# A change to a kernel

A Trainium2 kernel in Tile for eight cores. Each change is traced through the code before it is run; then its result is given, and at the end why.

## The inputs

From the reference program:

~~~python
D_MODEL = 2048
BATCH = 1
SEQ = 1024
DEPTH = 2
CHUNK = 64
Q_BLOCK = 128
N_A_LAYERS = DEPTH // 2
N_B_LAYERS = DEPTH - N_A_LAYERS
MLA_HEADS = 16
MLA_NOPE = 128
MLA_ROPE = 64
MLA_V = 128
Q_RANK = 512
KV_RANK = 512
MLA_WIDTH = MLA_HEADS * MLA_V
MLA_IN = Q_RANK + KV_RANK + MLA_ROPE + MLA_WIDTH
ROPE_THETA = 10000.0
SW_HEADS = 32
SW_KV_HEADS = 4
SW_HEAD_DIM = 64
SW_WIDTH = SW_HEADS * SW_HEAD_DIM
WINDOW = 128
WIN_CHUNKS = WINDOW // CHUNK
ALIBI_MAX_EXP = 8.0
EPS = 1e-6
NEG = -1e30
kernel_name = "yoco_mla_swa_sink_hybrid"
_drawn_inputs = setup_float32
def setup_float32(seed: int = 0) -> dict:
    key = jax.random.key(0)
    ks = jax.random.split(key, 24)
    f32 = jnp.float32
    def w(k, shape, fan_in):
        return jax.random.normal(k, shape, f32) * (fan_in ** -0.5)
    def gain(k, shape):
        return 1.0 + 0.02 * jax.random.normal(k, shape, f32)
    nA, nB = N_A_LAYERS, N_B_LAYERS
    return {
        "x": jax.random.normal(ks[0], (BATCH, SEQ, D_MODEL), f32),
        "a_norm_g": gain(ks[1], (nA, D_MODEL)),
        "a_w_in": w(ks[2], (nA, D_MODEL, MLA_IN), D_MODEL),
        "a_q_norm_g": gain(ks[3], (nA, Q_RANK)),
        "a_w_uq": w(ks[4], (nA, Q_RANK, MLA_HEADS * (MLA_NOPE + MLA_ROPE)), Q_RANK),
        "a_kv_norm_g": gain(ks[5], (nA, KV_RANK)),
        "a_w_ukv": w(ks[6], (nA, KV_RANK, MLA_HEADS * (MLA_NOPE + MLA_V)), KV_RANK),
        "a_qn_g": gain(ks[7], (nA, MLA_NOPE)),
        "a_qr_g": gain(ks[8], (nA, MLA_ROPE)),
        "a_kn_g": gain(ks[9], (nA, MLA_NOPE)),
        "a_kr_g": gain(ks[10], (nA, MLA_ROPE)),
        "a_w_o": w(ks[11], (nA, MLA_WIDTH, D_MODEL), MLA_WIDTH),
        "kv_norm_g": gain(ks[12], (D_MODEL,)),
        "w_kv": w(ks[13], (D_MODEL, 2 * SW_KV_HEADS * SW_HEAD_DIM), D_MODEL),
        "k_norm_g": gain(ks[14], (SW_HEAD_DIM,)),
        "b_norm_g": gain(ks[15], (nB, D_MODEL)),
        "b_w_in": w(ks[16], (nB, D_MODEL, 2 * SW_WIDTH), D_MODEL),
        "b_q_norm_g": gain(ks[17], (nB, SW_HEAD_DIM)),
        "b_sinks": 0.5 * jax.random.normal(ks[18], (nB, SW_HEADS), f32),
        "b_w_o": w(ks[19], (nB, SW_WIDTH, D_MODEL), SW_WIDTH),
    }
def setup_float32(seed=0):
    import zlib
    import numpy as np
    out = dict(_drawn_inputs(seed))
    spreads = {}
    factors = {'a_norm_g': 8.0,
     'a_q_norm_g': 8.0,
     'a_kv_norm_g': 8.0,
     'a_qn_g': 8.0,
     'a_qr_g': 8.0,
     'a_kn_g': 8.0,
     'a_kr_g': 8.0,
     'kv_norm_g': 8.0,
     'k_norm_g': 8.0,
     'b_norm_g': 8.0,
     'b_q_norm_g': 8.0,
     'b_sinks': 5.718}
    for name, (base, spread) in spreads.items():
        noise = np.random.default_rng([zlib.crc32(name.encode()), seed]).standard_normal(out[name].shape)
        drawn = base * np.exp(spread * noise) if base else spread * noise
        out[name] = __import__('jax').numpy.asarray(drawn.astype(out[name].dtype))
    for name, factor in factors.items():
        out[name] = (out[name] * factor).astype(out[name].dtype)
    return out
def setup_inputs():
    return {k: jnp.asarray(v).astype(jnp.bfloat16) for k, v in setup_float32(0).items()}
~~~

## The kernel

This version passes the check below. Parts that the changes do not touch are left out, as marked.

~~~python
import numpy as np
import concourse.bass as bass
import concourse.tile as tile
from concourse import mybir
ALL8 = ("core_a", "core_b", "hbm")
GROUPS = [list(range(8))]
F32 = mybir.dt.float32
F16 = mybir.dt.float16
BF16 = mybir.dt.bfloat16
AF = mybir.ActivationFunctionType
ALU = mybir.AluOpType
AX = mybir.AxisListType
# ... lines 13 to 20 left out
def _tables():
# ... lines 22 to 38 left out
    nsl = np.broadcast_to(-slopes.reshape(8, 1, 4), (8, 128, 4)).copy()
# ... lines 40 to 44 left out
def kernel(tc, ins, outs):
# ... lines 46 to 65 left out
    from contextlib import ExitStack
    from concourse.replica_groups import get_cc_xor_peer_info
    incs = [sum(bin(get_cc_xor_peer_info(c * 8 + r, r).peer_dma_mask).count("1") for r in range(1, 8)) for c in range(16)]
    st = ExitStack()
    with st:
        wpool = st.enter_context(tc.sbuf_pool(name="wp", bufs=10))
        cp = st.enter_context(tc.sbuf_pool(name="cp", bufs=1))
        sa = st.enter_context(ExitStack())
        A = sa.enter_context(tc.sbuf_pool(name="A", bufs=1))
        ps_mm = st.enter_context(tc.psum_pool(name="ps_mm", bufs=2))
        ps_tr = st.enter_context(tc.psum_pool(name="ps_tr", bufs=2))
        PEONLY = {mybir.EngineType.PE}
        PAD = {mybir.EngineType.PE, mybir.EngineType.Activation, mybir.EngineType.DVE, mybir.EngineType.Pool}
        def hold(load, after):
            if after is not None:
# ... lines 81 to 83 left out
        def wload(srcs, after=None, hfs=(0, 1)):
# ... lines 85 to 99 left out
        def wat(tiles, dt=BF16):
            return lambda kt: (tiles[kt // 8][:] if dt is BF16 else tiles[kt // 8][:].bitcast(dt))[:, kt % 8, :]
# ... lines 102 to 163 left out
        def silu_gm(pool, psum, n, fs=None):
            gm = pool.tile([128, n], F32, name="gm")
            if fs is None:
                nc.vector.tensor_scalar_max(out=gm[:], in0=psum, scalar1=-40.0)
            else:
                nc.vector.tensor_scalar(out=gm[:], in0=psum, scalar1=fs, scalar2=-40.0, op0=ALU.mult, op1=ALU.max)
            return gm
        def silu_act(pool, gm, n, dst, eng=None):
            e = pool.tile([128, n], F32, name="ge", bufs=1)
            nc.scalar.activation(out=e[:], in_=gm[:], func=AF.Exp, scale=-1.0)
            nc.scalar.activation(out=e[:], in_=e[:], func=AF.Ln, bias=one[:], scale=1.0)
            nc.scalar.activation(out=e[:], in_=e[:], func=AF.Exp, scale=-1.0)
            (eng or nc.gpsimd).tensor_tensor(out=dst, in0=gm[:], in1=e[:], op=ALU.mult)
# ... lines 177 to 182 left out
        cc = st.enter_context(
            tc.collective(replica_groups=GROUPS, shared_outs=[kv_all[:], q_all[:], o_rcv[:]], sems=15)
        )
        with tc.sbuf_pool(name="A2", bufs=2) as A2, tc.psum_pool(name="psS", bufs=2) as psS:
# ... lines 187 to 197 left out
            def cnorm(p, g, name):
# ... lines 199 to 206 left out
                for b in range(2):
                    sl = slice(b * 256, b * 256 + 256)
                    nc.scalar.copy(out=hl[:, 0, sl], in_=cg[:, sl])
# ... lines 210 to 213 left out
            def ctrans(hl, dst, v):
# ... lines 215 to 217 left out
                if v == 0:
                    nc.scalar.copy(out=dst[:, 0:512], in_=pt[:])
# ... lines 220 to 238 left out
                pt = ps_tr.tile([128, 4, 128], BF16, name="pt", tag="tr")
# ... lines 240 to 251 left out
            with tc.manual_schedule(engines=PAD):
                wz = A.tile([128, 512], BF16, name="wz")
                nc.vector.memset(wz[:], 0.0)
                pz = ps_mm.tile([128, 512], F32, name="pmm", tag="mm")
# ... lines 256 to 260 left out
                pkv = ps_mm.tile([128, 512], F32, name="pmm", tag="mm")
                pkr = ps_mm.tile([128, 512], F32, name="pmm", tag="mm")
# ... lines 263 to 273 left out
                nc.vector.tensor_reduce(out=ssx[:], in_=ssx4[:], axis=AX.X, op=ALU.add)
                nc.vector.tensor_scalar(out=epsr[:], in0=ssx[:], scalar1=EPS / 2048, scalar2=EPS * EPS, op0=ALU.mult, op1=ALU.add)
# ... lines 276 to 280 left out
                hl = cnorm(pkv, g_ckv, "kv")
                pcq = ps_mm.tile([128, 512], F32, name="pmm", tag="mm")
                latent_mm(pcq, w_cq, 512, 0, 3)
                ptk = ps_tr.tile([128, 128], F16, name="ptk", tag="tr")
                nc.tensor.transpose(out=ptk[:], in_=krh[:], identity=id16[:])
                nc.scalar.copy(out=kv_my[:, 1024:1152], in_=ptk[:])
                latent_mm(pcq, w_cq, 512, 3, 4)
                ctrans(hl, kv_my, 0)
                latent_mm(pcq, w_cq, 512, 4, 5)
                ctrans(hl, kv_my, 1)
                xr = A.tile([128, 2048], F16, name="xr", tag="osnd")
                nc.vector.tensor_scalar_mul(out=xr[:], in0=xb[:], scalar1=rx[:])
                latent_mm(pcq, w_cq, 512, 5, 16)
                hlq = cnorm(pcq, g_cq, "q")
                h16 = A.tile([128, 16, 128], F16, name="h16", tag="hh")
                px = psS.tile([128, 16, 128], F16, name="px", tag="S0", bufs=1)
                for kt in range(16):
                    nc.tensor.transpose(out=px[:, kt, :], in_=xr[:, kt * 128 : kt * 128 + 128], identity=id16[:])
            gates, sgb, pgs = {}, {}, {}
            def gate_load(b, after):
                t = wpool.tile([128, 16, 256], BF16, name="w", tag="w")
                for q in range(2):
                    ld = nc.sync.dma_start(
                        out=t[:, q * 8 : q * 8 + 8, :],
                        in_=w_in[q * 1024 : q * 1024 + 1024, 1088 + b * 256 : 1344 + b * 256].rearrange("(k p) n -> p k n", p=128),
                    )
                    hold(ld, after)
                gates[b] = t
            inc = cc.remote_dma_broadcast_einops(kv_all[:], kv_my[:], remote_sem=cc.sems[0], repeat="R p f -> S p R f")
            cc.wait_inc(cc.sems[0], inc, acquire=[kv_all[:]])
            kv_trig = cc.last_trigger
            hold(nc.sync.dma_start(out=w_uq_t[:], in_=w_uq.rearrange("(k p) n -> p k n", p=128)), kv_trig)
            def gate(b, k0=0, k1=16):
                if k0 == 0:
                    pgs[b] = ps_mm.tile([128, 512], F32, name="pmm", tag="mm")
# ... lines 316 to 324 stand in the diff
                for j in range(2):
                    nc.tensor.transpose(out=pt[:, j, :], in_=sgb[b][:, j * 128 : j * 128 + 128], identity=id16[:])
                nc.scalar.copy(out=sgT[:, b * 2 : b * 2 + 2, :], in_=pt[:])
            KT = A.tile([128, 4, 1024], F16, name="KT")
            V = A.tile([128, 8, 256], F16, name="V", tag="lv")
            o_snd = A.tile([128, 8, 256], F16, name="o_snd", tag="osnd")
            R, QTs, Ss, Os, PTs = {}, {}, {}, {}, {}
            PK, PQ, KS = {}, {}, {}
            def projK(t):
                pk = ps_mm.tile([128, 512], F32, name="pmm", tag="mm")
                for v in range(2):
                    for k in range(4):
                        nc.tensor.matmul(
                            pk[:, 0:256],
                            kv_all[:, t, (v * 4 + k) * 128 : (v * 4 + k + 1) * 128],
                            w_ukv_t[:, k, :].rearrange("p (h c) -> p h c", h=2)[:, :, 0:128],
                            start=(v + k == 0), stop=(v == 1 and k == 3),
                        )
                for k in range(4):
                    nc.tensor.matmul(
                        pk[:, 256:512],
                        kv_all[:, t, k * 128 : (k + 1) * 128],
                        w_ukv_t[:, k, :].rearrange("p (h c) -> p h c", h=2)[:, :, 128:256],
                        start=(k == 0), stop=(k == 3),
                    )
                PK[t] = pk
            def projQ(t):
                pq = ps_mm.tile([128, 512], F32, name="pmm", tag="mm")
                for v in range(2):
                    for k in range(4):
                        nc.tensor.matmul(
                            pq[:, 0:384],
                            q_all[:, t, (v * 4 + k) * 128 : (v * 4 + k + 1) * 128],
                            w_uq_t[:, k, :],
                            start=(v + k == 0), stop=(v == 1 and k == 3),
                        )
                PQ[t] = pq
            def normK_act(t):
                pk = PK[t]
                sk = A2.tile([128, 2], F32, name="sk")
                for h in range(2):
                    nc.scalar.activation(out=junk[:, 0:128], in_=pk[:, h * 128 : h * 128 + 128], func=AF.Square, accum_out=sk[:, h : h + 1])
                rk = rsqrt(A2, sk[:], 2, 1.0 / 128, "rk")
                ks = A2.tile([128, 4, 128], F16, name="ks", bufs=3)
# ... lines 369 to 371 left out
            def normK_dve(t):
                pk = PK.pop(t)
# ... lines 374 to 382 left out
            def normQ(t, rope=None):
                rope = rope or nc.gpsimd
                pq = PQ.pop(t)
                sq = A2.tile([128, 4], F32, name="sqs")
# ... lines 387 to 391 left out
                rq = rsqrt(A2, sq[:], 4, 1.0 / 128, "rq")
                qs = A2.tile([128, 2, 128], F16, name="qs")
                qr = A2.tile([128, 2, 64], F32, name="qr")
                for h in range(2):
                    nc.vector.scalar_tensor_tensor(
                        out=qr[:, h, :], in0=pq[:, h * 192 + 128 : h * 192 + 192], scalar=rq[:, 2 + h : 3 + h], in1=gqr[:], op0=ALU.mult, op1=ALU.mult
                    )
                for h in range(2):
                    nc.vector.scalar_tensor_tensor(
                        out=qs[:, h, :], in0=pq[:, h * 192 : h * 192 + 128], scalar=rq[:, h : 1 + h], in1=gqk[:], op0=ALU.mult, op1=ALU.mult
                    )
                qa = A2.tile([128, 2, 64], F32, name="qa")
                qb = A2.tile([128, 2, 64], F32, name="qb")
                cb = lambda lo, hi: cs_t[:, t, lo:hi].unsqueeze(1).to_broadcast([128, 2, hi - lo])
                rope.tensor_tensor(out=qb[:, :, 0:32], in0=qr[:, :, 32:64], in1=cb(64, 96), op=ALU.mult)
                rope.tensor_tensor(out=qb[:, :, 32:64], in0=qr[:, :, 0:32], in1=cb(96, 128), op=ALU.mult)
                rope.tensor_tensor(out=qa[:], in0=qr[:], in1=cb(0, 64), op=ALU.mult)
                qrd = A2.tile([128, 2, 2, 64], F16, name="qrd")
                for d in range(2):
                    rope.tensor_tensor(out=qrd[:, :, d, :], in0=qa[:], in1=qb[:], op=ALU.add)
                R[t] = (qs, qrd)
            def transK(t):
                ks, _ = KS.pop(t)
                pt = ps_tr.tile([128, 512], F16, name="ptk4", tag="tr")
                for j in range(4):
                    nc.tensor.transpose(out=pt[:, j * 128 : j * 128 + 128], in_=ks[:, j, :], identity=id16[:])
                nc.vector.tensor_copy(out=KT[:, :, t * 128 : t * 128 + 128], in_=pt[:].rearrange("p (a b) -> p a b", a=4))
            def transQ(t):
                qs, qrd = R.pop(t)
                pt = ps_tr.tile([128, 512], F16, name="ptq4", tag="tr")
                for h in range(2):
                    nc.tensor.transpose(out=pt[:, h * 128 : h * 128 + 128], in_=qs[:, h, :], identity=id16[:])
                for h in range(2):
                    nc.tensor.transpose(out=pt[:, 256 + h * 128 : 384 + h * 128], in_=qrd[:, h, :, :].rearrange("p a b -> p (a b)"), identity=id16[:])
                QT = A2.tile([128, 4, 128], F16, name="QT")
                nc.scalar.copy(out=QT[:].rearrange("p a b -> p (a b)"), in_=pt[:])
                QTs[t] = QT
# ... lines 429 to 441 stand in the diff
            units = [(t, h) for t in range(6) for h in range(2)] + [(6, 0), (7, 0), (6, 1), (7, 1)]
            slot = {u: i % 2 for i, u in enumerate(units)}
            def scores(t, h):
                QT = QTs[t]
                nk = (t + 1) * 128
                S = psS.tile([128, 1024], F32, name="S", tag="S%d" % slot[t, h], bufs=1)
                for k0 in range(0, nk, 512):
                    k1 = min(nk, k0 + 512)
                    last = k1 == nk
                    nc.tensor.matmul(S[:, k0:k1], QT[:, h, :], KT[:, h, k0:k1], start=True, stop=False)
                    nc.tensor.matmul(S[:, k0:k1], QT[:, h, :], KT[:, 2 + h, k0:k1], start=False, stop=False)
                    nc.tensor.matmul(S[:, k0:k1], QT[:, 2 + h, :], kv_all[:, k0 // 128 : k1 // 128, 1024:1152], start=False, stop=not last)
                    if last:
                        nc.tensor.matmul(S[:, nk - 128 : nk], m1, m2, start=False, stop=True)
                nm = A2.tile([128, 1], F32, name="nm%d" % slot[t, h])
                nc.vector.tensor_reduce(out=nm[:], in_=S[:, 0:nk], axis=AX.X, op=ALU.max, negate=True)
                Ss[t, h] = (S, nm)
            def smax(t, h):
                S, nm = Ss[t, h]
                nk = (t + 1) * 128
                P = A2.tile([128, 1024], F16, name="P%d" % slot[t, h], bufs=1)
                l = A2.tile([128, 1], F32, name="l%d" % slot[t, h])
                nc.scalar.activation(out=P[:, 0:nk], in_=S[:, 0:nk], func=AF.Exp, bias=nm[:], accum_out=l[:])
                Ss[t, h] = (S, P, l)
            def ptrans(t, h):
                S, P, l = Ss[t, h]
                nk = (t + 1) * 128
                pt = ps_tr.tile([128, 1024], F16, name="ptp", tag="tr")
                for j in range(t + 1):
                    nc.tensor.transpose(out=pt[:, j * 128 : j * 128 + 128], in_=P[:, j * 128 : j * 128 + 128], identity=id16[:])
                PT = A2.tile([128, 1024], F16, name="PT%d" % slot[t, h], bufs=1)
                nc.vector.tensor_copy(out=PT[:, 0:nk], in_=pt[:, 0:nk])
                rl = A2.tile([128, 1], F32, name="rl%d" % slot[t, h])
                nc.vector.reciprocal(out=rl[:], in_=l[:])
                PTs[t, h] = (PT, rl)
            def pv(t, h):
                S, P, l = Ss.pop((t, h))
                PT, rl = PTs.pop((t, h))
                po = ps_tr.tile([128, 128], F32, name="po", tag="tr")
                for j in range(t + 1):
                    nc.tensor.matmul(po[:], PT[:, j * 128 : j * 128 + 128], V[:, j, h * 128 : h * 128 + 128], start=(j == 0), stop=(j == t))
                if h == 0:
                    Os[t] = A2.tile([128, 256], F16, name="ob", bufs=3)
                nc.scalar.activation(out=Os[t][:, h * 128 : h * 128 + 128], in_=po[:], func=AF.Copy, scale=rl[:])
            def otr(t):
                o = Os.pop(t)
# ... lines 488 to 505 left out
            with tc.manual_schedule(engines=PAD):
# ... lines 507 to 559 left out
                gate_act(0)
                for t in range(5):
# ... lines 562 to 571 left out
                    else:
                        gate_act(t)
# ... lines 574 to 584 left out
                    if t == 0:
                        gate_tr(0)
                        gate(1)
                        gate_act(1)
                    if t == 1:
                        gate_tr(1)
                    if t == 2:
                        gate(2)
                        gate_act(2)
# ... lines 594 to 601 left out
                transQ(7)
                smax(6, 0)
                wkv_scale(0, 4)
                pv(5, 0)
                gate_act(5)
                scores(7, 0)
                ptrans(5, 1)
                otr(4)
                gate_tr(4)
                wkv_scale(4, 8)
                pv(5, 1)
                smax(7, 0)
                scores(6, 1)
                ptrans(6, 0)
                gate(6)
                smax(6, 1)
                wkv_scale(8, 12)
                pv(6, 0)
                otr(5)
                gate_act(6)
                scores(7, 1)
                ptrans(7, 0)
                wkv_scale(12, 16)
                gate_tr(5)
                pv(7, 0)
                smax(7, 1)
                ptrans(6, 1)
                otr1([6, 7], 0)
                inc0 = o_send(0)
                pv(6, 1)
                ptrans(7, 1)
                gate(7, 0, 8)
                gate_tr(6)
                pv(7, 1)
                gate(7, 8, 12)
                otr1([6, 7], 1)
# ... lines 638 to 657 stand in the diff
                for kt in range(k0, k1):
                    nc.vector.tensor_scalar_mul(out=w_in2(kt), in0=w_bin(kt), scalar1=gT[:, 32 + kt : 33 + kt])
            x1 = B.tile([128, 2048], F32, name="x1")
            ss = B.tile([128, 4], F32, name="ss4")
            jk = B.tile([128, 512], BF16, name="jk")
            s0 = B.tile([128, 1], F32, name="s0")
            is0 = B.tile([128, 1], F32, name="is0")
            snd3 = B.tile([128, 514], F16, name="snd3")
            pieces = [q_all[:, :, 0:512], q_all[:, :, 512:1024], kv_all[:, :, 0:512], kv_all[:, :, 512:1026]]
            xss = {}
            def wo_ev(b):
                sl = slice(b * 512, b * 512 + 512)
                p = pws.pop(b)
                nc.vector.tensor_add(out=x1[:, sl], in0=p[:], in1=xb[:, sl])
                nc.scalar.activation(out=jk[:], in_=x1[:, sl], func=AF.Square, accum_out=ss[:, b : b + 1])
                if b == 0:
                    t0 = B.tile([128, 1], F32, name="t0")
                    nc.vector.scalar_tensor_tensor(out=t0[:], in0=ss[:, 0:1], scalar=4.0, in1=ssx[:], op0=ALU.mult, op1=ALU.add)
                    nc.scalar.activation(out=t0[:], in_=t0[:], func=AF.Ln, bias=eps[:], scale=1.0 / 2048)
                    nc.scalar.activation(out=s0[:], in_=t0[:], func=AF.Exp, scale=-0.5)
                    nc.scalar.activation(out=is0[:], in_=t0[:], func=AF.Exp, scale=0.5)
                xs = B2.tile([128, 512], F16, name="xs")
                nc.vector.tensor_scalar_mul(out=xs[:], in0=x1[:, sl], scalar1=s0[:])
                xss[b] = xs
            def wo_tr(b):
                xs = xss.pop(b)
                pt = ps_tr.tile([128, 512], F16, name="ptx", tag="tr")
                for j in range(4):
                    nc.tensor.transpose(out=pt[:, j * 128 : j * 128 + 128], in_=xs[:, j * 128 : j * 128 + 128], identity=id16[:])
                if b < 3:
                    snd = B.tile([128, 512], F16, name="snd%d" % b)
                    nc.vector.tensor_copy(out=snd[:], in_=pt[:])
                else:
                    snd = snd3
                    s1 = B.tile([128, 1], F32, name="s1")
                    nc.vector.tensor_reduce(out=s1[:], in_=ss[:], axis=AX.X, op=ALU.add)
                    r1 = rsqrt(B, s1[:], 1, 1.0 / 2048, "r1")
                    f1 = B.tile([128, 1], F32, name="f1")
                    nc.vector.tensor_mul(out=f1[:], in0=r1[:], in1=is0[:])
                    nc.vector.tensor_copy(out=snd3[:, 512:513], in_=f1[:])
                    nc.vector.tensor_sub(out=snd3[:, 513:514], in0=f1[:], in1=snd3[:, 512:513])
                    nc.scalar.copy(out=snd3[:, 0:512], in_=pt[:])
                inc = cc.remote_dma_broadcast_einops(pieces[b], snd[:], remote_sem=cc.sems[3 + b], repeat="R p f -> S p R f")
                cc.wait_inc(cc.sems[3 + b], inc, acquire=[pieces[b]])
# ... lines 702 to 704 left out
            fT = B.tile([128, 8], F32, name="fT")
            efT = B.tile([128, 8], F32, name="efT")
            KA = B.tile([128, 8, 128], F16, name="KA")
            KB = B.tile([128, 8, 128], F16, name="KB")
            Va = B.tile([128, 8, 64], F16, name="Va")
            Vb = B.tile([128, 8, 64], F16, name="Vb")
            nc.gpsimd.memset(KA[:, 0, 64:128], 0.0)
            nc.gpsimd.memset(Va[64:128, 0, :], 0.0)
            o2_snd = B.tile([128, 8, 256], F16, name="o2_snd")
            SS, ON, PQ, PG, QN, QT2, SB, PT2, OG, SG = {}, {}, {}, {}, {}, {}, {}, {}, {}, {}
            nsinks = B.tile([128, 4], F32, name="nsinks")
            def f_prep():
                nc.vector.tensor_scalar_mul(out=nsinks[:], in0=sinks[:], scalar1=-1.0)
                nc.vector.tensor_add(out=fT[:], in0=kv_all[:, :, 1024], in1=kv_all[:, :, 1025])
                rf = B.tile([128, 8], F32, name="rf")
                nc.vector.reciprocal(out=rf[:], in_=fT[:])
                nc.vector.scalar_tensor_tensor(out=efT[:], in0=rf[:], scalar=EPS, in1=rf[:], op0=ALU.mult, op1=ALU.mult)
            def qkv(t, k0, k1):
                if k0 == 0:
                    PQ[t] = ps_mm.tile([128, 512], F32, name="pmm", tag="mm")
                p = PQ[t]
                for kt in range(k0, k1):
                    nc.tensor.matmul(p[:, 0:256], h2(kt, t), w_in2(kt)[:, 0:256], start=(kt == 0), stop=False)
                    nc.tensor.matmul(p[:, 256:384], h2(kt, t), wkv16[:, kt, :], start=False, stop=(kt == 15))
            QA = {}
            def qn_act(t):
                p = PQ[t]
                sq = B2.tile([128, 320], F32, name="sq")
# ... lines 733 to 735 left out
            def qn_red(t):
                sq = QA.pop(t)
                s5 = B2.tile([128, 5], F32, name="s5")
                nc.vector.tensor_reduce(out=s5[:], in_=sq[:].rearrange("p (h d) -> p h d", d=64), axis=AX.X, op=ALU.add)
                nc.scalar.activation(out=s5[:], in_=s5[:], func=AF.Ln, bias=efT[:, t : t + 1], scale=1.0 / 64)
                r5 = B2.tile([128, 5], F32, name="r5")
# ... lines 742 to 746 left out
            def qn_fin(t):
                p = PQ.pop(t)
                r5 = QA.pop(t)
                qn = B2.tile([128, 6, 64], F16, name="qn")
# ... lines 751 to 757 left out
            def T(t):
                qn = QN.pop(t)
                pt = ps_tr.tile([128, 3, 128], F16, name="ptq2", tag="tr")
                for j in (2, 0, 1):
                    nc.tensor.transpose(out=pt[:, j, :], in_=qn[:, 2 * j : 2 * j + 2, :].rearrange("p a b -> p (a b)"), identity=id16[:])
                qt = B2.tile([128, 2, 128], F16, name="QT2")
                nc.vector.tensor_copy(out=KB[:, t, :], in_=pt[:, 2, :])
                nc.vector.tensor_copy(out=qt[:], in_=pt[:, 0:2, :])
                nc.vector.tensor_copy(out=KA[:, t, 0:64], in_=pt[:, 2, 0:64])
                if t + 1 < NT:
                    nc.gpsimd.tensor_copy(out=KA[:, t + 1, 64:128], in_=KB[:, t, 64:128])
                QT2[t] = qt
            def S2(t):
                qt = QT2.pop(t)
                S = [psB.tile([128, 2, 128], F32, name="S2%d" % e) for e in range(2)]
                for h in range(4):
                    o0 = (h % 2) * 64
                    nc.tensor.matmul(S[h % 2][0:64, h // 2, :], qt[o0 : o0 + 64, h // 2, 0:64], KA[o0 : o0 + 64, t, :], start=True, stop=True)
                    nc.tensor.matmul(S[h % 2][64:128, h // 2, :], qt[o0 : o0 + 64, h // 2, 64:128], KB[o0 : o0 + 64, t, :], start=True, stop=True)
                SS[t] = S
            MM = {}
            def sm_sb(t):
                S = SS.pop(t)
                sb = B2.tile([128, 4, 128], F32, name="sb")
                for h in range(4):
                    nc.vector.scalar_tensor_tensor(
                        out=sb[:, h, :], in0=dist[:, min(t, 1), :], scalar=nsl[:, h : h + 1], in1=S[h % 2][:, h // 2, :], op0=ALU.mult, op1=ALU.add
                    )
                MM[t] = sb
            def sm_max(t):
                sb = MM[t]
                m4 = B2.tile([128, 4], F32, name="m4")
                nc.vector.tensor_reduce(out=m4[:], in_=sb[:], axis=AX.X, op=ALU.max)
                MM[t] = (sb, m4)
            def sm_nm(t):
                sb, m4 = MM[t]
                nm = B2.tile([128, 4], F32, name="nm")
                nc.vector.scalar_tensor_tensor(out=nm[:], in0=m4[:], scalar=-1.0, in1=nsinks[:], op0=ALU.mult, op1=ALU.min)
                es = B2.tile([128, 4], F32, name="es")
                nc.vector.tensor_add(out=es[:], in0=nm[:], in1=sinks[:])
                MM[t] = (sb, nm, es)
            def sm_exp(t):
                sb, nm, es = MM.pop(t)
                P2 = B2.tile([128, 4, 128], F16, name="P2")
                l4 = B2.tile([128, 4], F32, name="l4")
                for h in range(4):
# ... lines 804 to 822 stand in the diff
                    nc.tensor.matmul(po[0:64, h, :], PT[:, h, 0:64], Va[:, t, :], start=True, stop=True)
                    nc.tensor.matmul(po[64:128, h, :], PT[:, h, 64:128], Vb[:, t, :], start=True, stop=True)
                on = B2.tile([128, 4, 64], F16, name="on", bufs=5)
                nc.vector.tensor_tensor(out=on[:], in0=po[:], in1=rl[:].unsqueeze(2).to_broadcast([128, 4, 64]), op=ALU.mult)
                ON[t] = on
            def og2(t, pr=(0, 1), eng=None):
                if t not in OG:
                    OG[t] = B2.tile([128, 256], F16, name="og2", bufs=4)
                c0, n = pr[0] * 128, len(pr) * 128
                (eng or nc.vector).tensor_tensor(
                    out=OG[t][:, c0 : c0 + n], in0=ON[t][:].rearrange("p a b -> p (a b)")[:, c0 : c0 + n], in1=SG[t, pr[0]], op=ALU.mult
                )
            GM = {}
            def gate2(key, k0=0, k1=16):
                if key not in PG:
                    if key == (1,):
                        PG[key] = psB.tile([128, 256], F32, name="po2", tag="po2")
                    elif key[0] == 6:
                        PG[key] = ps_mm.tile([128, 512], F32, name="pmm", tag="mm")[:, 0:256]
                    else:
                        PG[key] = psB.tile([128, 256], F32, name="pg", tag="pg")
                p = PG[key]
                if len(key) == 1:
                    for kt in range(k0, k1):
                        nc.tensor.matmul(p[:], h2(kt, key[0]), w_in2(kt)[:, 256:512], start=(kt == 0), stop=(kt == 15))
                else:
                    t0_, t1_, pr = key
                    for u in range(k0 * 2, k1 * 2):
                        kt = u % 16
                        nc.tensor.matmul(
                            p[:, u // 16 * 128 : u // 16 * 128 + 128], h2(kt, (t0_, t1_)[u // 16]), w_in2(kt)[:, 256 + pr * 128 : 384 + pr * 128],
                            start=(kt == 0), stop=(kt == 15),
                        )
            def gm2(key):
                p = PG.pop(key)
                gm = B2.tile([128, 256], F32, name="gm")
                ts = key[:1] if len(key) == 1 else key[:2]
                n = 256 // len(ts)
                for i, t in enumerate(ts):
                    nc.vector.tensor_scalar(
                        out=gm[:, i * n : i * n + n], in0=p[:, i * n : i * n + n], scalar1=fT[:, t : t + 1], scalar2=-40.0, op0=ALU.mult, op1=ALU.max
                    )
                GM[key] = gm
            def silu2(key, eng=None):
                sg = B2.tile([128, 256], F16, name="sg2", bufs=5)
                silu_act(B2, GM.pop(key), 256, sg[:], eng)
                if len(key) == 1:
                    SG[key[0], 0] = sg[:]
                else:
                    SG[key[0], key[2]] = sg[:, 0:128]
                    SG[key[1], key[2]] = sg[:, 128:256]
            def G2(t, pr=(0, 1)):
                og = OG[t]
                pt = ps_tr.tile([128, 256], F16, name="ptg2", tag="tr")
                for j in pr:
                    nc.tensor.transpose(out=pt[:, j * 128 : j * 128 + 128], in_=og[:, j * 128 : j * 128 + 128], identity=id16[:])
                c0, n = pr[0] * 128, len(pr) * 128
                nc.vector.tensor_copy(out=o2_snd[:, t, c0 : c0 + n], in_=pt[:, c0 : c0 + n])
            def G2p(ts, j):
                pt = ps_tr.tile([128, 512], F16, name="ptg2", tag="tr")
                for i, t in enumerate(ts):
                    nc.tensor.transpose(out=pt[:, i * 128 : i * 128 + 128], in_=OG[t][:, j * 128 : j * 128 + 128], identity=id16[:])
                nc.vector.tensor_copy(
                    out=o2_snd[:, ts[0] : ts[0] + len(ts), j * 128 : j * 128 + 128],
                    in_=pt[:, 0 : len(ts) * 128].rearrange("p (a b) -> p a b", b=128),
                )
            def o2_send(h):
                return cc.remote_dma_broadcast_einops(
                    o_rcv[:, :, h * 128 : h * 128 + 128], o2_snd[:, :, h * 128 : h * 128 + 128], remote_sem=cc.sems[(7, 14)[h]], rearrange="R p S f -> S p R f"
                )
            def o2_wait(h, inc):
# ... lines 894 to 904 stand in the diff
                        start=(kt == 0), stop=(kt == 15),
                    )
# ... lines 907 to 941 stand in the diff
                qkv(1, 12, 16)
                qn_act(1)
                gate2((0,), 12, 16)
# ... lines 945 to 964 stand in the diff
                    qkv(i, 8, 12)
# ... lines 966 to 971 stand in the diff
                        O2(i - 3)
                        if i < 7:
                            og2(i - 3, eng=nc.gpsimd)
                    if i >= 4:
                        G2(i - 4)
                    if g is not None:
                        gate2((g,), 8, 16)
                    S2(i - 1)
                    sm_sb(i - 1)
                    qn_red(i)
                    sm_max(i - 1)
                    qn_fin(i)
# ... lines 984 to 1036 stand in the diff
            for b, (c0, n) in enumerate(spans):
                sl = slice(c0, c0 + n)
                if b >= 2:
                    bwo_mm(b, 0)
                bwo_mm(b, 1)
                p = pbw[b]
                ob = B2.tile([128, 512], BF16, name="ob")
                nc.vector.tensor_add(out=ob[:, 0:n], in0=p[:, 0:n], in1=x1[:, sl])
                oall = (kv_all, q_all)[c0 // 1024][:].bitcast(BF16)[:, :, c0 % 1024 : c0 % 1024 + n]
                nc.sync.dma_start(out=orow[:, 0, sl], in_=ob[:, 0:n])
                for arm in tc.SwitchCoreId([mybir.EngineType.Pool], n=128):
                    me = arm.logical % 8
                    if me == 0:
                        cc.wait_inc(cc.sems[8 + b], incs[arm.logical // 8], acquire=[oall])
                    else:
                        peer = get_cc_xor_peer_info(arm.logical, me)
                        cc.remote_dma(
                            oall[:, me, :], ob[:, 0:n], remote_sem=cc.sems[8 + b],
                            pid=peer.peer_pid, routing_id=peer.peer_routing_id, dma_engine_mask=peer.peer_dma_mask,
                        )
                nc.sync.dma_start(out=orow[:, 1:8, sl], in_=oall[:, 1:8, :])
~~~

## The check

Each version is built for the chip and then run in the instruction-level simulator with its race detector on. The run must end, and the outputs must be finite and agree with the reference within bounds. A version can fail by a data race, a semaphore race, a deadlock, NaN or inf, wrong values, a read of memory that it has not written, or a refusal by the build. The simulator fills memory that was never written with NaN and refuses most reads of bytes that still belong to an earlier tile. Tile gives a tile its slot at its first write; tiles of one tag take their slots in the order in which the code first writes them, while other ready work may be reordered; a deadlock over slots is found when the kernel is built. The race detector takes semaphore waits and drains, with what follows from them, as order. Queue order serves between TensorE's matmuls and transposes, except in the row-tile case below; on another engine it does not order a compute instruction's write after an earlier compute instruction's read, whatever the distance. It also counts as data races, when nothing orders them, two engines on one PSUM bank and 32-partition quadrant, reads included; two matmuls from different row tiles of one tiling mode into one bank and quadrant; and two Pool instructions in which different Q7 cores both read or both write the same 16 partitions, the cores being counted from each operand's start partition. A wait on an engine's compute instruction covers its earlier compute instructions. Most reads of SBUF or PSUM bytes last written under another tensor's name are refused, padding included.

## Change 1, to the kernel above

~~~diff
--- before.py
+++ after.py
@@ -316,9 +316,9 @@
                 p = pgs[b]
                 for kt in range(k0, k1):
                     nc.tensor.matmul(p[:, 0:256], h16[:, kt, :], gates[b][:, kt, :], start=(kt == 0), stop=(kt == 15))
-            def gate_act(b):
+            def gate_act(b, eng=None):
                 sg = cp.tile([128, 256], F16, name="sg", bufs=2)
-                silu_act(A2, silu_gm(A2, pgs.pop(b)[:, 0:256], 256), 256, sg[:])
+                silu_act(A2, silu_gm(A2, pgs.pop(b)[:, 0:256], 256), 256, sg[:], eng)
                 sgb[b] = sg
             def gate_tr(b):
                 pt = ps_tr.tile([128, 2, 128], F16, name="ptg", tag="tr")
@@ -429,13 +429,13 @@
             def wkv_scale(k0, k1):
                 for kt in range(k0, k1):
                     nc.vector.tensor_scalar_mul(out=wkv16[:, kt, :], in0=wkv[:, kt, :], scalar1=gT[:, 16 + kt : 17 + kt])
-            pws, wpools = {}, {}
+            pws = {}
             def og_prep(par, c0, c1):
                 g = sgT[:].rearrange("p (c h) f -> p c h f", h=2)[:, c0:c1, par, :]
                 nc.vector.tensor_mul(out=g, in0=o_rcv[:, c0:c1, par * 128 : par * 128 + 128], in1=g)
             def wo_mm(b, par, c0=0, c1=8):
                 if par == 0 and c0 == 0:
-                    pws[b] = wpools.get(b, ps_mm).tile([128, 512], F32, name="pmm" if b < 2 else "pw%d" % b, tag="mm" if b < 2 else "pw%d" % b)
+                    pws[b] = ps_mm.tile([128, 512], F32, name="pmm", tag="mm")
                 for c in range(c0, c1):
                     kt = c * 2 + par
                     nc.tensor.matmul(pws[b][:], sgT[:, kt, :], wo[b](kt), start=(kt == 0), stop=(kt == 15))
@@ -638,20 +638,16 @@
                 gate(7, 12, 16)
                 inc1 = o_send(1)
                 t_bin += wload(bin_srcs, cc.last_trigger, (1,))
-                gate_act(7)
                 o_wait(0, inc0)
                 og_prep(0, 0, 7)
+                gate_act(7, nc.vector)
                 wo_mm(0, 0, 0, 7)
                 gate_tr(7)
                 og_prep(0, 7, 8)
                 wo_mm(0, 0, 7, 8)
-                wo_mm(1, 0)
                 o_wait(1, inc1)
         sa.close()
-        with tc.sbuf_pool(name="B", bufs=1) as B, tc.sbuf_pool(name="B2", bufs=2) as B2, ExitStack() as psx:
-            psw_st = ExitStack()
-            psW = psw_st.enter_context(tc.psum_pool(name="psW", bufs=1))
-            wpools[2] = wpools[3] = psW
+        with tc.sbuf_pool(name="B", bufs=1) as B, tc.sbuf_pool(name="B2", bufs=2) as B2, tc.psum_pool(name="psB", bufs=1) as psB:
             w_in2 = wat(t_bin, F16)
             w_bin = wat(t_bin)
             def bin_scale(k0, k1):
@@ -804,19 +800,22 @@
                     nc.scalar.activation(out=P2[:, h, :], in_=sb[:, h, :], func=AF.Exp, bias=nm[:, h : h + 1], accum_out=l4[:, h : h + 1])
                 nc.scalar.activation(out=es[:], in_=es[:], func=AF.Exp)
                 SB[t] = (P2, l4, es)
-            def X2(t):
+            def X2(t, eng=None):
                 P2, l4, es = SB[t]
                 pt = ps_tr.tile([128, 4, 128], F16, name="ptp2", tag="tr")
                 for h in range(4):
                     nc.tensor.transpose(out=pt[:, h, :], in_=P2[:, h, :], identity=id16[:])
                 PT = B2.tile([128, 4, 128], F16, name="PT2")
-                nc.scalar.copy(out=PT[:], in_=pt[:])
+                if eng is None:
+                    nc.scalar.copy(out=PT[:], in_=pt[:])
+                else:
+                    eng.tensor_copy(out=PT[:], in_=pt[:])
                 PT2[t] = PT
-            def O2(t):
+            def O2(t, eng=None):
                 P2, l4, es = SB.pop(t)
                 PT = PT2.pop(t)
                 rl = B2.tile([128, 4], F32, name="rl")
-                nc.gpsimd.tensor_tensor(out=l4[:], in0=l4[:], in1=es[:], op=ALU.add)
+                (eng or nc.gpsimd).tensor_tensor(out=l4[:], in0=l4[:], in1=es[:], op=ALU.add)
                 nc.vector.reciprocal(out=rl[:], in_=l4[:])
                 po = psB.tile([128, 4, 64], F32, name="po2", tag="po2")
                 for h in range(4):
@@ -894,11 +893,11 @@
                 cc.wait_inc(cc.sems[(7, 14)[h]], inc, acquire=[o_rcv[:, :, h * 128 : h * 128 + 128]])
             spans = [(0, 512), (512, 512), (1024, 512), (1536, 256), (1792, 256)]
             pbw = {}
-            def bwo_mm(b, par):
+            def bwo_mm(b, par, ca=0, cb=8):
                 c0, n = spans[b]
-                if par == 0:
+                if par == 0 and ca == 0:
                     pbw[b] = ps_mm.tile([128, 512], F32, name="pmm", tag="mm")
-                for c in range(8):
+                for c in range(ca, cb):
                     kt = 2 * c + par
                     nc.tensor.matmul(
                         pbw[b][:, 0:n], o_rcv[:, c, par * 128 : par * 128 + 128], bwo[c0 // 512](kt)[:, c0 % 512 : c0 % 512 + n],
@@ -907,35 +906,35 @@
             with tc.manual_schedule(engines=PAD):
                 og_prep(1, 0, 4)
                 og_prep(1, 4, 8)
-                bin_scale(0, 6)
                 wo_mm(0, 1)
+                bin_scale(0, 8)
                 wo_ev(0)
-                wo_mm(1, 1)
+                wo_mm(1, 0)
+                wo_mm(1, 1, 0, 4)
+                wo_tr(0)
+                wo_mm(1, 1, 4, 8)
                 wo_ev(1)
                 wo_mm(2, 0)
-                wo_tr(0)
-                bin_scale(6, 8)
-                wo_mm(2, 1, 0, 4)
                 wo_tr(1)
-                wo_mm(2, 1, 4, 8)
+                bin_scale(8, 12)
+                wo_mm(2, 1)
                 wo_ev(2)
-                bin_scale(8, 10)
                 wo_mm(3, 0)
                 wo_tr(2)
+                bin_scale(12, 16)
                 wo_mm(3, 1)
-                bin_scale(10, 12)
                 wo_ev(3)
-                psw_st.close()
-                psB = psx.enter_context(tc.psum_pool(name="psB", bufs=1))
-                qkv(0, 0, 4)
+                qkv(0, 0, 8)
                 wo_tr(3)
                 h2_trig = cc.last_trigger
-                bin_scale(12, 16)
-                qkv(0, 4, 8)
                 f_prep()
+                gate2((0,), 0, 8)
+                qkv(1, 0, 8)
+                gate2((1,), 0, 8)
                 qkv(0, 8, 12)
-                qkv(1, 0, 12)
-                gate2((0,), 0, 12)
+                qkv(1, 8, 12)
+                gate2((0,), 8, 12)
+                gate2((1,), 8, 12)
                 qkv(0, 12, 16)
                 qn_act(0)
                 qn_red(0)
@@ -945,20 +944,18 @@
                 qn_fin(0)
                 qn_red(1)
                 gm2((0,))
-                gate2((1,), 0, 8)
+                gate2((1,), 12, 16)
                 T(0)
                 qn_fin(1)
-                gate2((1,), 8, 16)
+                qkv(2, 0, 4)
                 S2(0)
                 sm_sb(0)
                 gm2((1,))
                 sm_max(0)
                 sm_nm(0)
-                silu2((0,))
-                silu2((1,))
                 for i in range(2, NT):
                     g = {3: 2, 5: 3}.get(i)
-                    qkv(i, 0, 8)
+                    qkv(i, 4 if i == 2 else 0, 8)
                     if i >= 3:
                         X2(i - 3)
                     sm_exp(i - 2)
@@ -966,6 +963,8 @@
                     T(i - 1)
                     qkv(i, 12, 16)
                     qn_act(i)
+                    if i in (2, 3, 4, 6):
+                        silu2(({2: 0, 3: 1, 4: 2, 6: 3}[i],))
                     if g is not None:
                         gate2((g,), 0, 8)
                     if i >= 3:
@@ -984,53 +983,54 @@
                     sm_nm(i - 1)
                     if g is not None:
                         gm2((g,))
-                        silu2((g,))
                 A_, B_, C_, D_ = (4, 5, 0), (6, 7, 0), (4, 5, 1), (6, 7, 1)
                 gate2(A_, 0, 8)
                 X2(5)
                 sm_exp(6)
                 gate2(A_, 8, 16)
+                gm2(A_)
+                gate2(B_, 0, 8)
                 T(7)
-                gm2(A_)
                 silu2(A_)
-                gate2(B_, 0, 8)
+                gate2(B_, 8, 16)
                 S2(7)
                 sm_sb(7)
                 sm_max(7)
                 sm_nm(7)
                 sm_exp(7)
-                O2(5)
-                gate2(B_, 8, 16)
-                X2(6)
                 gm2(B_)
-                silu2(B_)
+                O2(5, nc.vector)
+                silu2(B_, nc.vector)
                 gate2(C_, 0, 8)
-                O2(6)
+                X2(6, nc.vector)
                 og2(4, (0,))
                 og2(5, (0,))
-                X2(7)
+                gate2(C_, 8, 16)
+                O2(6, nc.vector)
                 G2p([4, 5], 0)
-                gate2(C_, 8, 16)
-                O2(7)
+                X2(7, nc.vector)
                 og2(6, (0,))
+                gate2(D_, 0, 8)
+                O2(7, nc.vector)
                 og2(7, (0,))
-                gm2(C_)
                 G2p([6, 7], 0)
                 inc0 = o2_send(0)
-                silu2(C_)
-                gate2(D_)
+                gm2(C_)
+                gate2(D_, 8, 16)
+                silu2(C_, nc.vector)
+                gm2(D_)
+                silu2(D_, nc.vector)
                 og2(4, (1,))
                 og2(5, (1,))
                 G2p([4, 5], 1)
-                gm2(D_)
-                silu2(D_, nc.vector)
                 bwo = [wat(wload([(b_wo, b * 512, 512)], h2_trig)) for b in range(4)]
                 o2_wait(0, inc0)
-                bwo_mm(0, 0)
+                bwo_mm(0, 0, 0, 4)
                 og2(6, (1,))
                 og2(7, (1,))
                 G2p([6, 7], 1)
                 inc1 = o2_send(1)
+                bwo_mm(0, 0, 4, 8)
                 bwo_mm(1, 0)
                 o2_wait(1, inc1)
             orow = out[0].rearrange("(r p) f -> p r f", p=128)
~~~

### Trace

1. Hunks in order.
- `gate_act(b, eng=None)`: the last multiply of the gate may go to another engine; buffers `gm`, `ge`, `sg`.
- `wo_mm`: every `pws[b]` now comes from `ps_mm`, tag "mm", two slots; `wpools` is gone.
- End of phase A: `gate_act(7, nc.vector)` moves behind `og_prep(0, 0, 7)`; `wo_mm(1, 0)` leaves. `psW` is removed and `psB` opens at once.
- `X2` and `O2` get an `eng` for the PT copy and the `l4 + es` add.
- `bwo_mm` gets a range `ca, cb`.
- Schedule of phase B: `bin_scale`, `wo_*`, `qkv` and `gate2` are reordered; `qkv(2, 0, 4)` moves ahead of the loop; `silu2` of 0 to 3 moves into the loop.
- Tail: `O2(5..7)`, `X2(6..7)`, `silu2(B_..D_)` go to `nc.vector`, and the gates are reordered.

2. PSUM space. Is there room for `psB` from the start? `ps_mm` has 2 banks and `ps_tr` 2. `psS` (S0, S1, two banks each) has closed. `psB` has S20, S21, po2 and pg at one bank each with bufs=1. The sum is 2 + 2 + 4 = 8 banks, the whole of PSUM.

3. "mm" slots through the output projection. `gate(6)` and `gate(7)` hold both. `wo_mm(0, 0, 0, 7)` takes gate 6's slot, released by `gate_act(6)`. Block 1 takes gate 7's slot, which `gate_act(7, nc.vector)` reads through `silu_gm` on VectorE. That clamp stands before `gate_tr(7)` and needs only the finished `gate(7)`. Block 2 follows `wo_ev(0)`, block 3 follows `wo_ev(1)`, `qkv(0)` follows `wo_ev(2)`, `qkv(1)` follows `wo_ev(3)`. Each releasing read is already issued.

4. Accumulation groups. `wo_mm(1, 1, 0, 4)` and `(4, 8)` keep start at kt == 0 (par 0, c 0) and stop at kt == 15. `wo_tr(0)` between them writes another bank. `qkv(0)`, `qkv(1)`, `gate2((0,))` and `gate2((1,))` are open together in four banks: mm, mm, pg, po2. The Trainium skill states that a `first_mm` clears bits only in its own bank, so none clears another. `qkv(2, 0, 4)` followed by `qkv(2, 4, 8)` allocates once, because k0 == 4 skips the `tile` call. Its slot is that of `qkv(0)`, popped in `qn_fin(0)` earlier.

5. Are the scaled weights ready for `qkv(0, 0, 8)`? `bin_scale` runs over 0-8, 8-12 and 12-16, all ahead of it, so each kt is scaled exactly once. `f_prep()` precedes the first `gm2`, which reads `fT`.

6. `gm` (bufs=2) with deferred `silu2`. Order of first writes: 0, 1, 2, 3, A, B, C, D. gm 2 (end of i=3) needs silu2 of 0, issued at i=2. gm 3 (i=5) needs silu2 of 1 at i=3. A needs 2 (i=4), B needs 3 (i=6), C needs A, D needs B; all are issued earlier. `og2(3)` at i=6 reads `SG[3, 0]`, which `silu2((3,))` writes a few lines above it. `sg2` with 5 slots: B over 0, C over 1, D over 2, all read inside the loop.

7. PSUM tags of the tail: A_ and C_ take pg, with `gm2(A_)` before `gate2(C_, 0, 8)`. B_ takes the mm slot of `qkv(6)`, D_ that of `qkv(7)`, then bwo 0 after `gm2(B_)` and bwo 1 after `gm2(D_)`. No cycle here.

8. New operands: `eng.tensor_copy(out=PT, in_=pt)` on VectorE has one PSUM input and an F16 SBUF output. The `l4 + es` add has F32 SBUF operands. Both are legal.

9. Small tiles of `B2` in the tail. `es` is `B2.tile([128, 4], F32, name="es")` with no bufs of its own, so it has the pool's 2 slots. It is first written on VectorE in `sm_nm(t)`: `nc.vector.tensor_add(out=es[:], in0=nm[:], in1=sinks[:])`. Its last read is in `O2(t)`: `(eng or nc.gpsimd).tensor_tensor(out=l4[:], in0=l4[:], in1=es[:], op=ALU.add)`. Slots alternate: es 0 in slot 0, es 1 in slot 1, ..., es 5 in slot 1, es 6 in slot 0, es 7 in slot 1.
- First trip, i=2: `sm_nm(1)` takes slot 1, which is unused.
- Middle trip, i=4: `O2(1)` is issued, then `sm_nm(3)` takes slot 1 of es 1. Fine.
- Last trip, i=7: `O2(4)` is issued, then `sm_nm(6)` takes slot 0 of es 4. Fine.
- Tail: `sm_nm(7)` comes before `O2(5, ...)`. es 7 needs the slot of es 5, and es 5 is not released until the add of `O2(5)` has read it.

10. Who issues that add? Before the change it was `nc.gpsimd`. VectorE stood at the write of es 7, while Pool, whose queue does not stand behind that write, executed the add of `O2(5)`: its inputs come from `sm_exp(5)`, done at i=7. After the change the call is `O2(5, nc.vector)`. The block is `tc.manual_schedule(engines=PAD)`, and PAD contains DVE, so the VectorE stream follows the code: `sm_nm(7)`, the clamps of `gm2(B_)`, then the add of `O2(5)`. The write of es 7 waits for an instruction behind it in its own queue. The Trainium skill gives VectorE's queue as strict FIFO, so nothing can overtake.

11. Could the slot come free some other way? The other readers of es 5 are the Exp in `sm_exp(5)` and the add; the add is required for `l4`. No other tile bears the name `es` in the printed lines, and a third slot would need a `bufs=3` which is absent. The cycle does not depend on timing.

12. `l4`, also 2 slots: l4 7 is first written by ACT in `sm_exp(7)` and needs the reads of l4 5 in `O2(5)`, which are now all on VectorE and stuck behind the es write. That extends the same knot to ACT, but would not form one alone, since VectorE's `O2(5)` does not wait for `sm_exp(7)`; `gm2(B_)` ahead of it needs only PE.

13. Remaining places: `PT2` 7 over PT2 5 follows the matmuls of `O2(5)`. `ge` (bufs=1) under `silu2(C_)` and `silu2(D_)` on VectorE is released by an earlier multiply. `bwo_mm(0, 0, 0, 4)` then `(4, 8)` allocates once. Nothing further is found.

14. Weighing. One fault stands: es 7 in slot 1 waits on a later instruction of the same ordered engine. It is certain on every schedule that keeps the manual order, and it is met at build time, before any value is computed. The forecast is a slot deadlock on VectorE between `sm_nm(7)` and `O2(5, nc.vector)`.

Verdict before the run: it deadlocks (chance of passing: 4 in 100).

### Result

The version deadlocked.

~~~text
concourse.bass_interp.DeadlockException: Deadlock detected!
Tile l4_2984 (needed by I-2985, InstActivation from kernel.py::800) is waiting for a slot of tag 'l4' (without tag= or offset=, a tile's tag is its name) of pool 'B2' (bufs=2); all of that tag's slots are held by l4_2783, l4_2890.
Tile es_2981 (needed by I-2982, InstTensorTensor from kernel.py::793) is waiting for a slot of tag 'es' (without tag= or offset=, a tile's tag is its name) of pool 'B2' (bufs=2); all of that tag's slots are held by es_2756, es_2863.
If the tiles on a line above must be live at the same time, raise bufs= for their tag or give some of them another tag.
Core 0, ins I-2986, InstActivation from kernel.py::800 deadlocked waiting for instruction I-2985, InstActivation from kernel.py::800 to start in instruction I-2986
Core 0, ins I-2987, InstActivation from kernel.py::800 deadlocked waiting for instruction I-2986, InstActivation from kernel.py::800 to start in instruction I-2987
Core 0, ins I-2989, InstActivation from kernel.py::801 deadlocked waiting for instruction I-2982, InstTensorTensor from kernel.py::793 to complete in instruction I-2989
Core 0, ins I-2989, InstActivation from kernel.py::801 deadlocked waiting for instruction I-2988, InstActivation from kernel.py::800 to start in instruction I-2989
Core 0, ins I-2991, InstTensorScalarPtr from kernel.py::861 deadlocked waiting for instruction I-2982, InstTensorTensor from kernel.py::793 to start in instruction I-2991
Core 0, ins I-2992, InstTensorScalarPtr from kernel.py::861 deadlocked waiting for instruction I-2991, InstTensorScalarPtr from kernel.py::861 to start in instruction I-2992
Core 0, ins I-2994, InstTensorTensor from kernel.py::818 deadlocked waiting for instruction I-2992, InstTensorScalarPtr from kernel.py::861 to start in instruction I-2994
Core 0, ins I-2995, InstReciprocal from kernel.py::819 deadlocked waiting for instruction I-2994, InstTensorTensor from kernel.py::818 to complete in instruction I-2995
[cut]
~~~

## Trying a fix

Steps 9 and 10 found this fault: es_2981, written by I-2982 in sm_nm(7), needs the slot of es_2756 (es 5), released by I-2994, the add of O2(5, nc.vector) behind it on VectorE. l4_2984 waits for the same O2(5), as in step 12.

~~~diff
--- before.py
+++ after.py
@@ -997,8 +997,8 @@
                 sm_sb(7)
                 sm_max(7)
+                O2(5, nc.vector)
                 sm_nm(7)
                 sm_exp(7)
                 gm2(B_)
-                O2(5, nc.vector)
                 silu2(B_, nc.vector)
                 gate2(C_, 0, 8)
~~~

The add and reciprocal of O2(5) now precede the writes of es 7 and l4 7, so both slots of bufs=2 suffice and SBUF use stays as it was. The multiply waits for PE behind S2(7), whose operands come from T(7); the PT2 5 copy precedes sm_exp(7) on ACT. O2(6) and O2(7) need no later slot. The remaining risk is a hidden fault in the tail or in left-out lines. Chance of passing: 87 in 100.

The patched version passed the check.

The run confirms that placing `O2(5, nc.vector)` ahead of `sm_nm(7)` clears the deadlock; the patched version was not run on a chip. The patch cures the fault and keeps every operation of the change on its engine. In VectorE's order `sm_nm(7)` now stands behind the multiply of `O2(5)`, which waits for that call's matmuls on PE. Whether the `l4` wait alone would build was not tested.

## Why change 1 failed

A tile gets its slot at its first write and keeps it until its last use, read or write, has finished, and inside a `manual_schedule` region each listed engine keeps code order. Both come from the check's rules and the `PAD` block. Before the change `sm_nm(7)` also stood ahead of `O2(5)`, but the add was on Pool, whose stream is not held by VectorE's write; the change put the add on VectorE, behind that write.

On a chip. The build stops while the instructions are being ordered, so no program exists and nothing reaches a chip.

The trace in hindsight. Steps 9 and 10 decided it and hold, and step 12's view that `l4` is drawn in fits the message.
False words: step 1, "`silu2` of 0 to 3 moves into the loop"; only 0 and 1 move in, while 2 and 3 were already there as `silu2((g,))` at the end of i=3 and i=5 and only move later, to i=4 and i=6. Step 1 also says that `silu2(B_..D_)` go to `nc.vector`; only B_ and C_ do, since `silu2(D_, nc.vector)` stood there before the change. Step 3, the clamp "needs only the finished `gate(7)`"; in VectorE order it also stands behind `og_prep(0, 0, 7)`. Step 12, `gm2(B_)` "needs only PE"; it also needs the `gm` slot freed by `silu2((3,))`, as step 6 counts. None alters the result. The patched version frees the `es` and `l4` slots of 5 together, so whether `l4` alone would build stays open (not run).

To carry over. When the last reader of a rotating tile moves to the engine that first writes the tag's tiles, under a manual schedule that lists that engine, count the tiles live at each first write: with n slots (two here) and tiles released in the order of their first writes, the reader of tile t-n must stand before the write of tile t in that engine's code order.
